# A change to a kernel

A Trainium2 kernel in Tile. Each change is traced through the code before it is run; then its result is given, and at the end why.

## The inputs

From the reference program:

~~~python
D_MODEL = 1024
BATCH = 1
SEQ = 256
DEPTH = 2
CHUNK = 64
N_A_LAYERS = DEPTH // 2
N_B_LAYERS = DEPTH - N_A_LAYERS
A_HEADS = 8
A_KEY_DIM = 128
A_VAL_DIM = D_MODEL // A_HEADS
A_FORGET_DIM = A_HEADS * A_KEY_DIM
A_IN_DIM = 2 * A_FORGET_DIM + 2 * D_MODEL
B_HEADS = 16
B_HEAD_DIM = D_MODEL // B_HEADS
B_DIM = B_HEADS * B_HEAD_DIM
B_PAST_CHUNKS = 8
B_BAND = (B_PAST_CHUNKS + 1) * CHUNK
REL_CLIP = 256
N_REL = REL_CLIP + CHUNK
FFN_DIM = -(-8 * D_MODEL // (3 * 256)) * 256
NORM_EPS = 1e-6
N_MOD = 6
MASK_VALUE = -1e30
MIN_FORGET = 1e-30
DEPTH_2 = 1
MEM_LEN = 256
EPS = 1e-6
HEAD_DIM = 64
ATTN_WIDTH = D_MODEL // 2
ATTN_Q_HEADS = ATTN_WIDTH // HEAD_DIM
ATTN_KV_HEADS = 2
ATTN_REP = ATTN_Q_HEADS // ATTN_KV_HEADS
KV_WIDTH = ATTN_KV_HEADS * HEAD_DIM
WINDOW = 128
ATTN_BLOCK = 128
SGU_WIDTH = D_MODEL - ATTN_WIDTH
SGU_GROUP_DIM = 64
SGU_GROUPS = SGU_WIDTH // SGU_GROUP_DIM
SGU_CHUNK = 128
IN_WIDTH = ATTN_WIDTH + 2 * KV_WIDTH + 2 * SGU_WIDTH
X_HEADS = 4
def setup_inputs(seed=0):
    out = dict(first_inputs(seed))
    for name, value in second_inputs(seed + 1).items():
        if name != "x":
            out[name + "_2"] = value
    return out
def setup_inputs(seed=0):
    import zlib
    import numpy as np
    out = dict(_drawn_inputs(seed))
    spreads = {}
    factors = {'norm_mix': 2.833,
     'a_out_norm': 3.177,
     'kv_norm': 8.0,
     'q_norm_2': 2.971,
     'attn_sinks_2': 3.686,
     'sgu_norm_2': 5.084,
     'norm_cross_2': 8.0,
     'norm_mem_2': 6.437,
     'cq_norm_2': 8.0,
     'ck_norm_2': 8.0,
     'norm_ffn_2': 8.0}
    for name, (base, spread) in spreads.items():
        noise = np.random.default_rng([zlib.crc32(name.encode()), seed]).standard_normal(out[name].shape)
        drawn = base * np.exp(spread * noise) if base else spread * noise
        out[name] = __import__('jax').numpy.asarray(drawn.astype(out[name].dtype))
    for name, factor in factors.items():
        out[name] = (out[name] * factor).astype(out[name].dtype)
    return out
~~~

## The kernel

This version passes the check below. Parts that the changes do not touch are left out, as marked.

~~~python
from collections import deque
from contextlib import ExitStack
from functools import partial
from itertools import chain, islice
import numpy as np
import concourse.bass as bass
import concourse.tile as tile
from concourse import mybir
from concourse.bass import ds
from concourse.masks import make_identity
F32 = mybir.dt.float32
F32R = mybir.dt.float32r
# ... lines 13 to 18 left out
PSUM = bass.MemoryType.PSUM
DRAM = bass.MemoryType.DRAM
P = 128
D = 1024
T = 256
KC = D // P
FFN = 2816
EPS = 1e-6
NEG = -1e30
NE = 32
# ... lines 29 to 34 stand in the diff
XB = 2
TB = 3
RL = 8
RA = 0.75
SEQ = ("rss", "srs", "srrs", "srs")
CAP = 64
COLS = {}
_n = 0
for _name, _w in [("nm0", 8), ("nf0", 8), ("nm1", 8), ("nf1", 8), ("kvn", 8), ("lb", 8), ("modb", 112),
# ... lines 44 to 68 left out
    before = i < j
# ... lines 70 to 76 left out
for _name, _w in [("masks", 192), ("before", 128), ("upto", 128), ("win", 256), ("iota", 257), ("two", 128)]:
    KOFF[_name] = (_n, _w)
    _n += _w
def build(tc, A, out, dbg=None):
    with ExitStack() as ctx:
        _build(ctx, tc, tc.nc, A, out, dbg or {})
def _build(ctx, tc, nc, A, out, dbg):
    cp = ctx.enter_context(tc.tile_pool(name="const", bufs=1))
# ... lines 85 to 91 stand in the diff
    gp = dense.enter_context(tc.tile_pool(name="dense", bufs=1))
    side = ctx.enter_context(ExitStack())
    sp = side.enter_context(tc.tile_pool(name="side", bufs=1, side="right"))
    def tap(name, ap):
        if name in dbg:
            nc.sync.dma_start(dbg[name], ap)
    h = cp.tile([P, KC, T], F32, name="h")
    crow = sp.tile([P, D], F32, tag="mt", name="crow", bufs=2)[0:1]
    nc.sync.dma_start(crow, A["rows"][:, ROWS["c"][0]:ROWS["c"][0] + D])
    for i in range(4):
        nc.sync.dma_start(h[:, 2 * i:2 * i + 2, :], A["xT"][i * 256:i * 256 + 256].rearrange("(k p) t -> p k t", p=P))
    cols = cp.tile([P, NCOL], F32, name="cols")
    nc.sync.dma_start(cols, A["cols"])
# ... lines 105 to 121 left out
    def kconst(pool, name):
        o, w = KOFF[name]
        t = pool.tile([P, w], F32, name="k_" + name)
        nc.sync.dma_start(t, A["consts"][:, o:o + w])
        return t
    def row(pool, name):
        o, w = ROWS[name]
        t = pool.tile([P, w], F32, name="row_" + name)
        src = A["rows"]
# ... lines 131 to 134 left out
    def uid(s):
        ctr[0] += 1
        return f"{s}{ctr[0]}"
# ... lines 138 to 143 left out
    def wtile(src, k=KC, n=512):
        src = src if isinstance(src, list) else [src]
        m = 2048 // n
        chunks = []
        for i in range(0, k, m):
            t = wslot(n)
            c = min(m, k - i)
            o = 0
            for x in src:
                wd = x.shape[-1]
                nc.sync.dma_start(t[:, :c, o:o + wd], x[i * P:(i + c) * P].rearrange("(k p) n -> p k n", p=P))
                o += wd
            chunks += [t[:, j, :] for j in range(c)]
        return chunks
    def split(raw, w=512, keep=lambda i: i):
        hi = gp.tile([P, w], F32R, tag="whi", name=uid("whi"), bufs=4)
        lo = gp.tile([P, w], F32R, tag="wlo", name=uid("wlo"), bufs=4)
        keep(nc.scalar.activation(hi, raw, AF.Copy))
        keep(nc.vector.tensor_sub(lo, raw, hi.bitcast(F32)))
        return hi, lo
    def mm3(o, lh, ll, rh, rl, first, last):
# ... lines 165 to 173 stand in the diff
    def pause(n):
        late.extend([lambda: None] * n)
    def flush():
        while late:
            late.popleft()()
    def tick():
        if late:
            late.popleft()()
        rate[1] += rate[0]
        while rate[1] >= 1 and rows_:
            rate[1] -= 1
            rows_.popleft()[1]()
        if not rows_:
            rate[1] = 0
    def steps_t(w, u, ps, n=512, ks=range(KC)):
        for i, k in enumerate(ks):
            hi, lo = split(w[k], n)
            for j in range(n // P):
                s = slice(j * P, (j + 1) * P)
                mm3(ps[j // 2][:, j % 2, :], hi[:, s], lo[:, s], u[0][:, k, :], u[1][:, k, :],
                    i == 0 and j % 2 == 0, i == KC - 1)
            tick()
            yield
    def steps_n(w, u, ps, n=512):
        for k in range(KC):
# ... lines 199 to 202 left out
            tick()
            yield
    def gemm_t(w, u, n=512, pool=None, ks=range(KC)):
        ps = [bank(pool) for _ in range(n // 256)]
        for _ in steps_t(w, u, ps, n, ks):
            pass
        return ps
    def flat2(pool=None):
        return [bank(pool).rearrange("p a b -> p (a b)") for _ in range(2)]
    def gemm_n(w, u, n=512, pool=None):
        ps = flat2(pool)
        for _ in steps_n(w, u, ps, n):
            pass
# ... lines 216 to 220 left out
    def inv_rms(ss, n, w=T, eps=0, pool=None):
        r, v, t = ((pool or tp_[0]).tile([P, w], F32, tag=f"rms_{x}{w}", name=uid(x), bufs=2 if x == "r" else 1) for x in "rvt")
        nc.scalar.activation(r, ss, AF.Ln, scale=1.0 / n, bias=epsc[:, eps:eps + 1])
        nc.scalar.activation(r, r, AF.Exp, scale=-0.5)
        nc.scalar.activation(v, ss, AF.Identity, scale=1.0 / n, bias=epsc[:, eps:eps + 1])
# ... lines 226 to 233 left out
    def sum_squares(src, scale=None, pool=pm, tag="mm"):
        ss = pool.tile([P, T], F32, tag=tag, name=uid("ss"))
        for kk in range(4):
            sq = tp_[0].tile([P, 2, T], F32, tag="sq", name=uid("sq"), bufs=2)
            if scale is None:
# ... lines 239 to 249 left out
    def put_u(u, k, src, gain, r, shift=None, keep=lambda i: i):
# ... lines 251 to 253 left out
        if shift is None:
            nc.scalar.activation(hi, t, AF.Copy)
            nc.vector.tensor_sub(lo, t, hi.bitcast(F32))
        else:
            keep(nc.scalar.activation(hi, t, AF.Identity, bias=shift))
# ... lines 259 to 272 left out
    for i in range(2):
        ps = bank(pa).rearrange("p a b -> p (a b)")
# ... lines 275 to 280 left out
    def mod_queue(g, gain=None):
        def one(j):
            w = sp.tile([P, D], F32, tag="mt", name=uid("mt"), bufs=2)
            nc.sync.dma_start(w, A["modT"][g, j * P:(j + 1) * P, :])
# ... lines 285 to 289 left out
    def mod_need(g):
        while any(x == g for x, _ in rows_):
            rows_.popleft()[1]()
    def mod_bias(g):
        o, _ = COLS["modb"]
        return cols[:, o + g * 8:o + g * 8 + 8]
    def mod_done(g, gain=None):
        nc.vector.tensor_add(modc[:, g, :], modr[:, g, :], mod_bias(g))
        if gain is not None:
            nc.vector.scalar_tensor_tensor(modc[:, g, :], modc[:, g, :], 1.0, colblk(gain), op0=ALU.add, op1=ALU.mult)
    def mcol(g):
        return lambda k: modc[:, g, k:k + 1]
    def residual(kk, ps, gate=None):
        if gate is None:
            nc.vector.tensor_add(hpair(kk), ps, hpair(kk))
        else:
            for k2 in range(2):
                k = 2 * kk + k2
                nc.vector.scalar_tensor_tensor(h[:, k, :], ps[:, k2, :], gate(k), h[:, k, :], op0=ALU.mult, op1=ALU.add)
    def out_proj(name, u, gate=None, done=None):
        for half in range(2):
            ps = gemm_t(wtile(A[name][:, half * 512:(half + 1) * 512]), u, pool=pa)
            for i in range(2):
                residual(2 * half + i, ps[i], gate)
            if done:
                done(half)
# ... lines 316 to 323 left out
    def mem_prepare():
        m = []
        for i in range(2):
            m.append(sp.tile([P, 4, T], F32, tag="mt", name=uid("mt"), bufs=2))
            nc.sync.dma_start(m[i], A["memT"][i * 512:i * 512 + 512].rearrange("(k p) t -> p k t", p=P))
        r = inv_rms(sum_squares(lambda kk: m[kk // 2][:, 2 * (kk % 2):2 * (kk % 2) + 2, :], None, pb, "bg"), D)
        for k in range(KC):
            late.append(partial(put_u, um, k, m[k // 4][:, k % 4, :], col("nmem", k), r))
    def mem_weight(name, c, pool=pb):
        w = sp.tile([P, KC, T], F32, tag="fw", name=uid("fw"))
# ... lines 334 to 345 stand in the diff
        for c in range(2):
            nc.tensor.matmul(ss, ones, sq[:, c * T:(c + 1) * T], start=c == 0, stop=c == 1)
        r = inv_rms(ss, 256)
        for c in range(2):
            nc.vector.scalar_tensor_tensor(e[:, c, :], e[:, c, :], col("ckn", c), r, op0=ALU.mult, op1=ALU.mult)
        nc.sync.dma_start(memk_d[:, 2 * hd:2 * hd + 2, :], e)
    def mem_v(c, pool=pb):
        w, ps, e = mem_weight("w_cv", c, pool)
# ... lines 354 to 366 left out
    ss = pm.tile([P, T], F32, tag="mm", name=uid("ss"))
# ... lines 368 to 373 left out
    fps = [[bank(pa) for _ in range(2)] for _ in range(2)]
    qps = [[bank(), bank()], [bank(), bank(pb)]]
# ... lines 376 to 378 left out
    parts = deque()
    def u_row(k):
        wm = wslot(D)
        for g in range(2):
            nc.sync.dma_start(wm[:, g, :], A["modT"][g, k * P:k * P + P, :])
        ws[k] = wslot(2048)
        nc.sync.dma_start(ws[k][:, 0, :], A["a_w_in"][k * P:k * P + P, 0:2048])
        one = slice(k, k + 1)
        mod_row(wm[:, 0, :], 0, k, keep)
        yield
        mod_row(wm[:, 1, :], 1, k, keep)
        yield
        keep(nc.scalar.activation(modc[:, 0, one], modr[:, 0, one], AF.Identity, bias=mod_bias(0)[:, one]))
        keep(nc.scalar.activation(modc[:, 1, one], modr[:, 1, one], AF.Identity, scale=col("nm0", k), bias=gb[:, one]))
        yield
        t = gp.tile([P, T], F32, tag="ut", name=uid("ut"), bufs=2)
        keep(nc.vector.scalar_tensor_tensor(t, h[:, k, :], mcol(1)(k), r, op0=ALU.mult, op1=ALU.mult))
        keep(nc.scalar.activation(u[0][:, k, :], t, AF.Identity, bias=mcol(0)(k)))
        yield
        keep(nc.vector.scalar_tensor_tensor(u[1][:, k, :], t, mcol(0)(k), u[0][:, k, :].bitcast(F32), op0=ALU.add, op1=ALU.subtract))
        yield
    def w_split(n):
# ... lines 401 to 405 left out
        yield
        keep(nc.vector.tensor_sub(lo, raw, hi.bitcast(F32)))
        yield
    for _ in chain(islice(row_ := u_row(0), 3), w_split(0), row_, w_split(1), w_split(2)):
        pass
    for n in range(4 * KC):
# ... lines 412 to 415 left out
        for c in SEQ[b]:
            next(row_ if c == "r" else sp_, None)
        hi, lo = parts.popleft()
        ps = (fps + qps)[n % 4]
# ... lines 420 to 422 left out
    with tc.tile_pool(name="hgrn", bufs=1, reuse_waits="tile") as hp:
# ... lines 424 to 443 left out
        def a_in(c):
            return wtile(A["a_w_in"][:, c * 512:(c + 1) * 512])
# ... lines 446 to 451 left out
        def f_head(hd, fast):
            if fast:
                nc.vector.tensor_scalar(kd[:, hd, :], f[:, hd, :], nomlb[:, hd:hd + 1], omlb[:, hd:hd + 1], op0=ALU.mult, op1=ALU.add)
            else:
                nc.scalar.activation(kd[:, hd, :], f[:, hd, :], AF.Identity, scale=nomlb[:, hd:hd + 1], bias=omlb[:, hd:hd + 1])
            nc.vector.tensor_scalar(f[:, hd, :], f[:, hd, :], omlb[:, hd:hd + 1], lb[:, hd:hd + 1], op0=ALU.mult, op1=ALU.add)
# ... lines 458 to 476 left out
        def blocks(hf):
            for j in range(4):
                for tt in range(2):
                    for bl in range(4):
                        yield j, tt, bl, 4 * hf + j, slice(tt * P + bl * 32, tt * P + bl * 32 + 32)
        def level(lv, hf):
            ah = at[:, 4 * hf:4 * hf + 4]
            if lv == 1:
                ps = bank().rearrange("p a (b c) -> p (a b) c", c=64)
                ps = ps.rearrange("p n (two c) -> p n two c", two=2)
                for j, tt, bl, hd, t in blocks(hf):
                    nc.tensor.matmul(ps[bl * 32:bl * 32 + 32, 2 * j + tt, :, :], kd[:, hd, t], qx[:, :, hd, t],
# ... lines 489 to 491 left out
            elif lv <= 16:
                ps = pm.tile([P, 8, 32], F32, tag="mm", name=uid("lv"))
                for j, tt, bl, hd, t in blocks(hf):
                    nc.tensor.matmul(ps[bl * 32:bl * 32 + 32, 2 * j + tt, :], kd[:, hd, t], qx[:, 1, hd, t],
# ... lines 496 to 502 left out
            elif lv == 32:
                ps = pm.tile([P, 4, 2, 32], F32, tag="mm", name=uid("l32"))
# ... lines 505 to 512 left out
            elif lv == 64:
                ps = pm.tile([P, 4, 2, 64], F32, tag="mm", name=uid("l64"))
# ... lines 515 to 519 left out
            else:
                ps = pm.tile([P, 4, P], F32, tag="mm", name=uid("l128"))
# ... lines 522 to 525 left out
        def v_steps(c):
            ps = flat2(pa)
            yield from steps_n(a_in(c), u, ps)
            for tt in range(2):
                nc.scalar.activation(v[:, tt, (c - 4) * 512:(c - 4) * 512 + 512], ps[tt], AF.Copy)
        def g_steps(c):
            ps = flat2(pa)
            yield from steps_n(a_in(c), u, ps)
# ... lines 534 to 536 left out
        fill = chain(v_steps(4), v_steps(5), g_steps(6), g_steps(7))
        for hf in range(2):
            for i in range(2):
                f_out(hf, i, fps[hf])
        next(fill)
        for hf in range(2):
# ... lines 543 to 545 left out
            next(fill)
            for i in range(2):
                q_out(hf, i, qps[hf])
            next(fill)
        for lv in (1, 2, 4, 8, 16, 32, 64, 128):
# ... lines 551 to 554 left out
            for hf in range(2):
# ... lines 556 to 558 left out
                next(fill, None)
                next(fill, None)
        for _ in fill:
            pass
        rate[0] = 0.75
        tap("v", v)
        table()
        oT = new_u()
        for hf in range(2):
# ... lines 568 to 574 stand in the diff
                    vs = slice(hd * P, hd * P + P)
                    nc.tensor.matmul(po[:, j, :], at[:, hd, tt, :], v[:, 0, vs], start=True, stop=tt == 0)
                    if tt == 1:
                        nc.tensor.matmul(po[:, j, :], at[:, hd, 2, :], v[:, 1, vs], start=False, stop=True)
                    sq = hp.tile([P, P], F32, tag="osq", name=uid("osq"), bufs=2)
                    nc.scalar.activation(sq, po[:, j, :], AF.Square, accum_out=ss[:, 4 * tt + j:4 * tt + j + 1])
            r = inv_rms(ss, P, 8, pool=gs)
            for tt in range(2):
                t = hp.tile([P, 4, P], F32, tag="ot", name=uid("ot"), bufs=2)
                for j in range(4):
                    hd = 4 * hf + j
                    nc.vector.scalar_tensor_tensor(t[:, j, :], pos[tt][:, j, :], r[:, 4 * tt + j:4 * tt + j + 1],
                                                   g[:, tt, hd * P:hd * P + P], op0=ALU.mult, op1=ALU.mult)
                tp = pm.tile([P, 4, P], F32, tag="mm", name=uid("tp"))
# ... lines 589 to 591 left out
                nc.scalar.activation(oT[0][o], tp, AF.Copy, scale=col("aon"))
                nc.vector.scalar_tensor_tensor(oT[1][o], tp, col("aon"), oT[0][o].bitcast(F32), op0=ALU.mult, op1=ALU.subtract)
        mem_v(0)
        mod_need(2)
        out_proj("a_w_out", oT, mcol(2))
    mod_need(4)
    tap("hm0", h)
    def ffn(layer, shift, scale, gate, filler):
        u = new_u()
        norm([(mcol(scale), mcol(shift), u)])
        filler()
        win, wout = A["ffn_w_in"][layer], A["ffn_w_out"][layer]
        with tc.tile_pool(name=f"ffn{layer}", bufs=2, reuse_waits="tile") as fp, \
                tc.tile_pool(name=f"fw{layer}", bufs=6, reuse_waits="tile") as fw:
            slots[:] = [fw] * 6 + [wp] * 6
            wcount[0] = 0
            acc = [bank(pa) for _ in range(4)]
            def second(bk, wo, hh, hl):
                for f2, half in ((0, 0), (1, 0), (0, 1), (1, 1)) if bk == 10 else ((0, 0), (0, 1), (1, 0), (1, 1)):
                        fc = bk * 2 + f2
                        hi, lo = split(wo[(bk % 2) * 2 + f2][:, half * 512:half * 512 + 512])
                        for j in range(4):
                            sl = slice(j * P, j * P + P)
                            mm3(acc[2 * half + j // 2][:, j % 2, :], hi[:, sl], lo[:, sl], hh[:, f2, :], hl[:, f2, :],
                                fc == 0 and j % 2 == 0, fc == 21)
                        tick()
            prev = None
            for bk in range(11):
                w = wtile([win[:, bk * 256:bk * 256 + 256], win[:, FFN + bk * 256:FFN + bk * 256 + 256]])
                if bk % 2 == 0:
                    nf = 4 if bk < 10 else 2
                    wo = wtile(wout[bk * 256:bk * 256 + nf * P, :], nf, D)
                ps = gemm_t(w, u)
                if prev is not None:
# ... lines 626 to 632 left out
                prev = (bk, wo, hh, hl)
# ... lines 634 to 636 left out
            for kk in range(4):
                residual(kk, acc[kk], mcol(gate))
# ... lines 639 to 645 left out
    def probabilities(ps, s, nk, nmax, sums, j):
        nc.scalar.activation(s[:, :nk], s[:, :nk], AF.Exp, bias=nmax[:, j:j + 1], accum_out=sums[:, j:j + 1])
    with tc.tile_pool(name="band", bufs=1, reuse_waits="tile") as bp:
# ... lines 649 to 651 left out
        for k in range(KC):
            put_u(u, k, h[:, k, :], mcol(13)(k), r, mcol(12)(k))
            pause(1 if k else 6)
            late.append(partial(put_u, u1, k, h[:, k, :], mcol(7)(k), r, mcol(6)(k)))
# ... lines 656 to 659 left out
        kT = bp.tile([P, 8, T], F32, name="kT")
        qz = bp.tile([P, 16, T], F32, name="qz")
        v = bp.tile([P, 2, D], F32, name="v1")
        nc.gpsimd.memset(qz[64:128, 0::2, :], 0.0)
        nc.gpsimd.memset(qz[0:64, 1::2, :], 0.0)
        def k_out(c, i, ps):
            nc.scalar.activation(kT[:, 4 * c + 2 * i:4 * c + 2 * i + 2, :], ps[i], AF.Copy)
        def v_out(c, tt, ps):
            nc.scalar.activation(v[:, tt, c * 512:c * 512 + 512], ps[tt], AF.Copy)
        def q_out(c, i, ps):
            h0 = 8 * c + 4 * i
            for e in range(2):
                rows = slice(64 * e, 64 * e + 64)
                nc.scalar.activation(qz[rows, h0 + e:h0 + 4:2, :], ps[i][rows], AF.Copy, scale=0.125)
        for c in range(2):
            ps = gemm_n(wtile(A["kv_w"][:, D + c * 512:D + c * 512 + 512]), u, pool=pa)
            late.extendleft([partial(v_out, c, tt, ps) for tt in range(2)])
        for c in range(2):
            ps = gemm_t(wtile(A["kv_w"][:, c * 512:c * 512 + 512]), u, pool=pa)
            late.extendleft([partial(k_out, c, i, ps) for i in range(2)])
        flush()
        for c in range(2):
            ps = gemm_t(wtile(A["b_w_q"][:, c * 512:c * 512 + 512]), u1, pool=pa)
# ... lines 683 to 693 stand in the diff
                hd = 2 * j + e
# ... lines 695 to 714 stand in the diff
                vs = slice((2 * j + e) * 64, (2 * j + e) * 64 + 64)
                ptp = pm.tile([P, 3, P], F32, tag="mm", name=uid("pt"))
# ... lines 717 to 723 stand in the diff
                    nc.scalar.activation(pT, ptp, AF.Copy)
                nc.tensor.matmul(po[rows, :], v[:, 0, vs], pT[:, 0:2, :].rearrange("p a b -> p (a b)"),
# ... lines 726 to 733 stand in the diff
    ffn(1, 9, 10, 11, lambda: mem_k(1))
    tap("hf1", h)
    with tc.tile_pool(name="blk2", bufs=1, reuse_waits="tile") as bp:
        sgun = row(bp, "sgun")
        sink = row(bp, "sink")
        win = kconst(bp, "win")
        upto = kconst(bp, "upto")
        two = kconst(bp, "two")
# ... lines 742 to 745 left out
        mem_k(2)
        qz = bp.tile([P, 8, T], F32, name="qz2")
        nc.gpsimd.memset(qz[64:128, 0::2, :], 0.0)
        nc.gpsimd.memset(qz[0:64, 1::2, :], 0.0)
        kT = bp.tile([P, T], F32, name="kT2")
# ... lines 751 to 756 left out
        nc.sync.dma_start(sw, A["sgu_wT"].rearrange("g j i -> j g i"))
        sb = bp.tile([P, 4, P], F32, name="sb")
        for e in range(2):
            src = A["sgu_b"]
            nc.sync.dma_start(sb[64 * e:64 * e + 64], bass.AP(tensor=src.tensor, offset=src.offset + e * P,
                                                              ap=[[0, 64], [2 * P, 4], [1, P]]))
        def q_out(i, ps):
            sq = squares(ps[i])
            ss = pm.tile([P, 512], F32, tag="mm", name=uid("ss"))
            nc.tensor.matmul(ss, two, sq, start=True, stop=True)
            r = inv_rms(ss, 64, 512, pool=bp)
            for e in range(2):
                rows = slice(64 * e, 64 * e + 64)
                nc.vector.scalar_tensor_tensor(qz[rows, 4 * i + e:4 * i + 4:2, :], ps[i][rows], qn8[rows, :],
                                               r[rows, :].rearrange("p (a b) -> p a b", a=2), op0=ALU.mult, op1=ALU.mult)
        def kv_out(ps):
            sq = squares(ps[:, 0, :], T)
            ss = pb.tile([P, T], F32, tag="bg", name=uid("ss"))
# ... lines 775 to 778 left out
            nc.vector.scalar_tensor_tensor(kT, ps[:, 0, :], col("kn"), r, op0=ALU.mult, op1=ALU.mult)
            tp = pm.tile([P, 2, P], F32, tag="mm", name=uid("vt"))
# ... lines 781 to 783 left out
        def x1_update():
            r1 = inv_rms(sum_squares(hpair), D, pool=bp)
            yield
            for k in range(KC):
                nc.vector.scalar_tensor_tensor(h[:, k, :], h[:, k, :], col("fin", k), r1, op0=ALU.mult, op1=ALU.mult)
                yield
        def ug_steps():
            w = wtile(A["w_in"][:, 1024:1536])
            pt, pn = bank(pa), bank(pa)
            for k in range(KC):
# ... lines 794 to 800 left out
                tick()
                yield
            nc.scalar.activation(uT[:, 2:4, :], pt, AF.Copy)
            nc.scalar.activation(g[:, :, 0:256], pn, AF.Copy)
            w = wtile(A["w_in"][:, 1536:1792], KC, 256)
            pn = bank(pb)
            for k in range(KC):
# ... lines 808 to 811 left out
                tick()
                yield
            png.append(pn)
        def pair(j):
            mx = small("mx2", 24, bufs=4)
            ss_ = []
            for e in range(2):
                hd = 2 * j + e
                ps = bank()
                for tt in range(2):
                    nk = P * (tt + 1)
                    nc.tensor.matmul(ps[:, tt, :nk], qz[:, hd, tt * P:tt * P + P], kT[:, :nk], start=True, stop=True)
                    s = bp.tile([P, T], F32, tag="s", name=uid("s"), bufs=8)
                    nc.vector.tensor_tensor_reduce(s[:, :nk], ps[:, tt, :nk], win[:, T - nk:], 1.0, -3e38,
                                                   op0=ALU.add, op1=ALU.max, accum_out=mx[:, 2 * e + tt:2 * e + tt + 1])
                    ss_.append((s, nk))
                sk = sink[:, j + 4 * e:j + 4 * e + 1]
                nc.vector.tensor_scalar(mx[:, 4 + 2 * e:6 + 2 * e], mx[:, 2 * e:2 * e + 2], sk, -1.0, op0=ALU.max, op1=ALU.mult)
                nc.vector.tensor_scalar(mx[:, 16 + 2 * e:18 + 2 * e], mx[:, 4 + 2 * e:6 + 2 * e], sk, None, op0=ALU.add)
            yield
            nc.scalar.activation(mx[:, 20:24], mx[:, 16:20], AF.Exp)
            for i, (s, nk) in enumerate(ss_):
                nc.scalar.activation(s[:, :nk], s[:, :nk], AF.Exp, bias=mx[:, 4 + i:5 + i], accum_out=mx[:, 8 + i:9 + i])
            nc.vector.tensor_add(mx[:, 8:12], mx[:, 8:12], mx[:, 20:24])
            nc.vector.reciprocal(mx[:, 12:16], mx[:, 8:12])
            for i, (s, nk) in enumerate(ss_):
                nc.vector.tensor_scalar_mul(s[:, :nk], s[:, :nk], mx[:, 12 + i:13 + i])
            yield
            po = poa[j // 2][:, j % 2, :]
            for e in range(2):
                rows = slice(64 * e, 64 * e + 64)
                ptp = pm.tile([P, 3, P], F32, tag="mm", name=uid("pt"))
                nc.tensor.transpose(ptp[:, 0, :], ss_[2 * e][0][:, 0:P], ident)
                nc.tensor.transpose(ptp[:, 1, :], ss_[2 * e + 1][0][:, 0:P], ident)
                nc.tensor.transpose(ptp[:, 2, :], ss_[2 * e + 1][0][:, P:T], ident)
                pT = bp.tile([P, 3, P], F32, tag="pT", name=uid("pT"), bufs=3)
                if e:
                    nc.vector.tensor_copy(pT, ptp)
                else:
                    nc.scalar.activation(pT, ptp, AF.Copy)
                vs = slice(64 * e, 64 * e + 64)
                nc.tensor.matmul(po[rows, :], v[:, 0, vs], pT[:, 0:2, :].rearrange("p a b -> p (a b)"),
                                 start=j % 2 == 0, stop=False, skip_group_check=True)
                nc.tensor.matmul(po[rows, P:], v[:, 1, vs], pT[:, 2, :], start=False, stop=True, skip_group_check=True)
            yield
        def gating():
# ... lines 858 to 866 left out
            yield
            ssb = pb.tile([P, T], F32, tag="bg", name=uid("ss"))
            for pp in range(2):
                ps = bank()
# ... lines 871 to 885 left out
                yield
# ... lines 887 to 889 left out
            yield
        ps = gemm_t(wtile(A["w_in"][:, 0:512]), u, pool=pa)
        late += [partial(q_out, i, ps) for i in range(2)]
        nc.vector.tensor_mul(sw, sw, upto[:, None, :].to_broadcast([P, 8, P]))
        ps = gemm_t(wtile(A["w_in"][:, 512:1024]), u, pool=pa)
# ... lines 895 to 898 left out
        fill = ug_steps()
        def fills(n):
            for _ in range(n):
                next(fill, None)
        fills(3)
        x1 = x1_update()
        next(x1)
        pairs = [pair(j) for j in range(4)]
        poa = None
        for step, n in enumerate((1, 2, 2, 2, 1, 0)):
            if step == 2:
                poa = [bank(pa) for _ in range(2)]
            for j in range(4):
                if 0 <= step - j < 3:
                    next(pairs[j])
            fills(n)
        sg = bp.tile([P, 4, T], F32, name="sg2")
        ssa = pm.tile([P, T], F32, tag="mm", name=uid("ss"))
# ... lines 917 to 922 left out
        mem_v(3, pm)
# ... lines 924 to 931 left out
        next(gate_steps)
# ... lines 933 to 935 left out
        for half in range(2):
            ps = [bank(pa) for _ in range(2)]
            halves.append((ps, steps_t(wtile(A["w_out"][:, half * 512:half * 512 + 512]), u, ps)))
        for i in range(8):
            next(halves[i // 4][1])
            if i >= 5:
                next(gate_steps, None)
            next(x1, None)
        for half in range(2):
            for _ in halves[half][1]:
                pass
            for i in range(2):
                residual(2 * half + i, halves[half][0][i])
    tap("x2", h)
    if True:
        u = new_u()
        norm([(lambda k: col("ncr", k), None, u)])
        mem_k(3)
        mkv = []
        def load_head(hd):
            if hd < 4:
                mkv.append([bp.tile([P, 2, T], F32, tag=x, name=uid(x), bufs=2) for x in ("mk", "mv")])
                nc.sync.dma_start(mkv[hd][0], memk_d[:, 2 * hd:2 * hd + 2, :])
                nc.sync.dma_start(mkv[hd][1], memv_d[:, :, hd * 256:hd * 256 + 256])
        side.close()
        mc = ctx.enter_context(tc.tile_pool(name="moe_c", bufs=1, side="right", reuse_waits="tile"))
        before = kconst(mc, "before")
        iota = kconst(mc, "iota")
        rw = ctx.enter_context(tc.tile_pool(name="moe_r", bufs=NR, side="right", reuse_waits="tile"))
        wr = rw.tile([P, KC, 256], F32, tag="w", name="wr")[:, :, 0:40]
        nc.sync.dma_start(wr, A["wr"].rearrange("(k p) n -> p k n", p=P))
        nc.vector.tensor_mul(wr, wr, colblk("nf2")[:, :, None].to_broadcast([P, KC, 40]))
        cross = ctx.enter_context(ExitStack())
        bp = cross.enter_context(tc.tile_pool(name="cross", bufs=1, side="right", reuse_waits="tile"))
# ... lines 970 to 974 left out
        def q_out(hd, ps):
            sq = squares(ps)
            ss = pm.tile([P, T], F32, tag="mm", name=uid("ss"))
# ... lines 978 to 980 left out
            for c in range(2):
                nc.vector.scalar_tensor_tensor(cqT[:, 2 * hd + c, :], ps[:, c, :], cq16[:, c:c + 1], r,
                                               op0=ALU.mult, op1=ALU.mult)
        def head(hd):
            mx = small("mx3", 8, bufs=4)
            ss_ = []
            for tt in range(2):
                ps = pm.tile([P, T], F32, tag="mm", name=uid("s"))
                for c in range(2):
                    nc.tensor.matmul(ps, cqT[:, 2 * hd + c, tt * P:tt * P + P], mkv[hd][0][:, c, :], start=c == 0, stop=c == 1)
                s = bp.tile([P, T], F32, tag="s", name=uid("s"), bufs=4)
                nc.vector.tensor_reduce(mx[:, tt:tt + 1], ps, AX.X, ALU.max, negate=True)
                nc.scalar.activation(s, ps, AF.Exp, bias=mx[:, tt:tt + 1], accum_out=mx[:, 2 + tt:3 + tt])
# ... lines 994 to 997 left out
            yield
            ptp = bank()
# ... lines 1000 to 1002 left out
            pT = bp.tile([P, 2, T], F32, tag="pT", name=uid("pT"), bufs=2)
            nc.scalar.activation(pT, ptp, AF.Copy)
            yield
            po = bank()
            for c in range(2):
                for kt in range(2):
                    nc.tensor.matmul(po[:, c, :], mkv[hd][1][:, kt, c * P:c * P + P], pT[:, kt, :],
                                     start=kt == 0, stop=kt == 1)
            put_hl(oT[0][:, 2 * hd:2 * hd + 2, :], oT[1][:, 2 * hd:2 * hd + 2, :], po)
            load_head(hd + 2)
            yield
        heads = [head(hd) for hd in range(4)]
        def go(hd):
            return lambda: next(heads[hd])
        ps = gemm_t(wtile(A["w_cq"][:, 0:512]), u, pool=pa)
        late += [partial(q_out, i, ps[i]) for i in range(2)]
        late += [lambda: None] * CP + [go(0), lambda: None, go(0)]
        ps = gemm_t(wtile(A["w_cq"][:, 512:1024]), u, pool=pa)
        flush()
        oT = new_u()
        co = []
        for half in range(2):
            acc = [bank(pa) for _ in range(2)]
            co.append((acc, steps_t(wtile(A["w_co"][:, half * 512:half * 512 + 512]), oT, acc)))
        for x in CSEQ:
# ... lines 1028 to 1031 left out
            elif x == "x":
                next(co[0][1])
            elif x == "y":
                next(co[1][1])
            else:
                next(heads[int(x)])
        cross.close()
        cw = ctx.enter_context(tc.tile_pool(name="moe_x", bufs=3, side="right", reuse_waits="tile"))
        lg = bank(pb).rearrange("p a b -> p (a b)")[:, 0:80].rearrange("p (t e) -> p t e", t=2)
        rows = {}
        ssn = small("ssn", 4, bufs=1)
        def logits(k, keep=lambda i: i):
            for tt in range(2):
# ... lines 1045 to 1052 stand in the diff
            nc.scalar.activation(sq, ps, AF.Square, accum_out=ssn[:, 2 * half + tt:2 * half + tt + 1])
            rows[half, tt] = ps
        for _ in range(4):
            next(co[0][1])
        next(co[0][1], None)
        for i in range(2):
            residual(i, co[0][0][i])
        next(co[1][1])
        late += [partial(token_rows, 0, tt) for tt in range(2)] + [partial(logits, k) for k in range(4)]
        for _ in co[1][1]:
            pass
        for i in range(2):
            residual(2 + i, co[1][0][i])
# ... lines 1066 to 1068 left out
        for tt in range(2):
# ... lines 1070 to 1074 left out
    with tc.tile_pool(name="moe_w", bufs=NL, reuse_waits="tile") as lw, \
            tc.tile_pool(name="moe", bufs=1, reuse_waits="tile") as bp:
# ... lines 1077 to 1081 left out
        for tt in range(2):
# ... lines 1083 to 1090 left out
        for tt in range(2):
            nc.vector.max(tl[:, tt], loc[:, tt])
            nc.vector.max_index(lidx[:, tt], tl[:, tt], loc[:, tt])
        ex = small("ex", 4, bufs=1).rearrange("p (t e) -> p t e", t=2)
        nc.vector.scalar_tensor_tensor(ex, gi.to_broadcast([P, 2, 2]), 8.0, lidx[:, :, 0:2], op0=ALU.mult, op1=ALU.add)
        o12 = bp.tile([P, 2, 2, NE], F32, name="o12")
        nc.vector.tensor_tensor(o12, iota[:, None, None, 0:NE].to_broadcast([P, 2, 2, NE]),
                                ex[:, :, :, None].to_broadcast([P, 2, 2, NE]), op=ALU.is_equal)
# ... lines 1099 to 1105 stand in the diff
            gsel = bp.tile([P, 2, 2, CAP], F32, tag="gsel", name=uid("gsel"))
            for tt in range(2):
                nc.vector.tensor_tensor(gsel[:, tt], rk[:, tt, es, None].to_broadcast([P, 2, CAP]),
                                        iota[:, None, places].to_broadcast([P, 2, CAP]), op=ALU.is_equal)
            return gsel
        nc.vector.scalar_tensor_tensor(rk, rps[:, 0:2, :], 1.0, oh, op0=ALU.add, op1=ALU.mult)
        gsel = select(slice(0, 2))
        xg = [bp.tile([P, 2, 512], F32, name=f"xg{half}") for half in range(2)]
        for half in range(2):
            for tt in range(2):
                nc.scalar.activation(xg[half][:, tt, :], rows[half, tt], AF.Copy, scale=rn[:, tt:tt + 1])
# ... lines 1117 to 1119 left out
        for tt in range(2):
            nc.scalar.activation(eg[:, tt], lg[:, tt, 0:4], AF.Exp, scale=rn[:, tt:tt + 1], bias=gt[:, 0, tt:tt + 1],
# ... lines 1122 to 1130 left out
        nc.vector.tensor_mul(gt[:, 7, :], gt[:, 7, :], gt[:, 2, :])
        gw = bp.tile([P, 2, NE], F32, name="gw")
        for tt in range(2):
            nc.vector.tensor_scalar_mul(o12[:, tt, 0, :], o12[:, tt, 0, :], gt[:, 6, tt:tt + 1])
            nc.vector.scalar_tensor_tensor(gw[:, tt, :], o12[:, tt, 1, :], gt[:, 7, tt:tt + 1], o12[:, tt, 0, :],
                                           op0=ALU.mult, op1=ALU.add)
        tap("gw", gw)
        def gather(gsel, keep=lambda i: i):
# ... lines 1139 to 1145 stand in the diff
                nc.scalar.activation(xe[k // 4][:, k % 4, :], ps, AF.Copy, scale=col("nf2", k))
                yield
        def load_pair(src, last=False):
            w = {}
            for nm in ("w1", "w3"):
                for kh in range(2):
                    for e in range(2):
                        t = wslot(512)
# ... lines 1154 to 1156 left out
            for half in range(2):
                ts = [wslot(512) for _ in range(2)]
                parts = 2 if last and half else 1
                n = 512 // parts
                for o in range(0, 512, n):
                    for e in range(2):
                        c0 = half * 512 + o
                        nc.sync.dma_start(ts[e][:, :, o:o + n], src("w2", e)[:, c0:c0 + n].rearrange("(k p) n -> p k n", p=P))
                for e in range(2):
                    for c in range(4):
                        w["w2", e, half, c] = ts[e][:, c, :]
            return w
        def hidden(w, xe, feed=None, keep=lambda i: i):
            hps = [pm.tile([P, 512], F32, tag="mm", name=uid("h")) for _ in range(2)]
            for i, nm in enumerate(("w1", "w3")):
                for k in range(KC):
                    for e in range(2):
                        keep(nc.tensor.matmul(hps[i][e * 64:e * 64 + 64, :], xe[k][:, e * 64:e * 64 + 64],
                                              w[nm, e, k], start=k == 0, stop=k == KC - 1))
                    if feed:
                        next(feed, None)
# ... lines 1178 to 1183 left out
        def outputs(w, hs, scat, done=None):
            tp = pm.tile([P, 4, P], F32, tag="mm", name=uid("ht"))
# ... lines 1186 to 1189 left out
            for half in range(2):
                n = 256 if done and half else 512
                for o in range(0, 512, n):
                    yp = pm.tile([P, 512], F32, tag="mm", name=uid("y"))
                    for c in range(4):
                        for e in range(2):
                            nc.tensor.matmul(yp[e * 64:e * 64 + 64, :n], hT[:, c, e * 64:e * 64 + 64],
                                             w["w2", e, half, c][:, o:o + n], start=c == 0, stop=c == 3)
                    ys = bp.tile([P, 512], F32, tag="t", name=uid("ys"), bufs=TB)
                    nc.scalar.activation(ys[:, :n], yp[:, :n], AF.Copy)
                    for i in range(n // 256):
                        kk = 2 * half + o // 256 + i
                        ap = bank(pa)
                        for k2 in range(2):
                            nc.tensor.matmul(ap[:, k2, :], ys[:, i * 256 + k2 * P:i * 256 + k2 * P + P], scat, start=True, stop=True)
                        residual(kk, ap)
                        if done:
                            done(kk)
        def scatter_matrix(gsel, e0):
            gwt = bp.tile([P, 2, 2, CAP], F32, tag="gwt", name=uid("gwt"), bufs=1)
            tp = pm.tile([P, T], F32, tag="mm", name=uid("st"))
# ... lines 1211 to 1219 left out
        def whole(feed):
            xe = next(feed)
            for _ in feed:
                pass
            return xe
        feed = gather(gsel, keep)
        xe = next(feed)
        for _ in range(GL):
            next(feed)
        sc = None
        for e0 in range(0, NE, 2):
            last = e0 == NE - 2
            w = load_pair(lambda nm, e: A[nm][e0 + e], last)
            hps = hidden(w, xe, feed, *([keep] if e0 == 0 else []))
            hs = gated(hps)
            if e0 == 0:
                sc = scatter_matrix(gsel, slice(0, 2))
            scat = sc
            if not last:
                gsel = select(slice(e0 + 2, e0 + 4))
                feed = gather(gsel)
                xe = whole(feed)
# ... lines 1242 to 1248 stand in the diff
        cnti = bp.tile([P, 1], I32, name="cnti")
        nc.vector.tensor_copy(cnti, cnt[:, 0:1])
        most = nc.values_load(cnti[0:1, 0:1], min_val=0, max_val=T)
        with tc.If(most > CAP):
            with tc.For_i(CAP, T, CAP) as r0:
                with tc.For_i(0, NE, 2) as e0:
                    gsel = select(ds(e0, 2), ds(r0 + 1, CAP))
                    xe = whole(gather(gsel))
                    wcount[0] = 0
                    w = load_pair(lambda nm, e: A[nm][ds(e0 + e, 1)].rearrange("o k n -> (o k) n"))
                    sc = scatter_matrix(gsel, ds(e0, 2))
                    outputs(w, gated(hidden(w, xe)), sc)
            for kk in range(4):
                write(kk)
def arrange(inputs):
# ... lines 1264 to 1266 left out
    pair = np.concatenate([np.concatenate([np.arange(64) + 64 * j, np.arange(64) + 64 * (j + 4)]) for j in range(4)])
    vec = {"nm0": g["norm_mix"][0], "nf0": g["norm_ffn"][0], "nm1": g["norm_mix"][1], "nf1": g["norm_ffn"][1],
# ... lines 1269 to 1271 left out
           "ona": g["out_norm_attn_2"][pair], "ons": g["out_norm_sgu_2"], "ncr": g["norm_cross_2"],
# ... lines 1273 to 1282 left out
    for n in ("a_w_in", "a_w_out", "b_w_q", "b_w_o"):
# ... lines 1284 to 1287 left out
    a["w_in"] = np.ascontiguousarray(np.concatenate([wi[:, pair], wi[:, 512:]], 1))
    wo = g["w_out_2"]
    a["w_out"] = np.ascontiguousarray(np.concatenate([wo[pair], wo[512:]]))
# ... lines 1291 to 1294 left out
    a["wr"] = np.ascontiguousarray(np.concatenate(
        [g["w_router_group_2"], g["w_router_group_2"], g["w_router_expert_2"].transpose(1, 0, 2).reshape(D, NE),
        ], 1))
    return a
def kernel(**inputs):
# ... lines 1300 to 1303 left out
    A = {n: nc.dram_tensor("in_" + n, a.shape, mybir.dt.from_np(a.dtype), kind="ExternalInput").ap()
         for n, a in arrays.items()}
    o = nc.dram_tensor("out_y", (D, T), F32, kind="ExternalOutput").ap()
    with tile.TileContext(nc) as tc:
        build(tc, A, o)
    r = run_bass_kernel_spmd(nc, [{"in_" + n: a for n, a in arrays.items()}], core_ids=[0])
    return np.ascontiguousarray(r.results[0]["out_y"].T)[None]
~~~

## The check

Each version is built for the chip and then run in the instruction-level simulator with its race detector on. The run must end, and the outputs must be finite and agree with the reference within bounds. A version can fail by a data race, a semaphore race, a deadlock, NaN or inf, wrong values, a read of memory that it has not written, or a refusal by the build. The simulator fills memory that was never written with NaN and refuses most reads of bytes that still belong to an earlier tile. Tile gives a tile its slot at its first write; tiles of one tag take their slots in the order in which the code first writes them, while other ready work may be reordered; a deadlock over slots is found when the kernel is built.

## Change 1, to the kernel above

~~~diff
--- before.py
+++ after.py
@@ -29,6 +29,10 @@
 NR = 9
 NL = 3
 MP = 2
+SB = 12
+PB = 2
+AS = 4
+FS = (0, 2, 2, 2, 2, 2, 2, 2, 2, 2)
 GL = 2
 CP = 2
 CSEQ = "p1q0x1x21yyx3xy2y233"
@@ -85,7 +89,7 @@
     gs = ctx.enter_context(tc.tile_pool(name="stats", bufs=1))
     wp = ctx.enter_context(tc.tile_pool(name="weights", bufs=6))
     pm = ctx.enter_context(tc.tile_pool(name="mm", bufs=3, space=PSUM))
-    pa = ctx.enter_context(tc.tile_pool(name="acc", bufs=4, space=PSUM))
+    pa = ctx.enter_context(tc.tile_pool(name="acc", bufs=1, space=PSUM))
     pb = ctx.enter_context(tc.tile_pool(name="bg", bufs=1, space=PSUM))
     dp = ctx.enter_context(tc.tile_pool(name="dram", bufs=1, space=DRAM))
     dense = ctx.enter_context(ExitStack())
@@ -165,9 +169,15 @@
         nc.tensor.matmul(o, lh, rh, start=first, stop=False, skip_group_check=True)
         nc.tensor.matmul(o, lh, rl, start=False, stop=False, skip_group_check=True)
         nc.tensor.matmul(o, ll, rh, start=False, stop=last, skip_group_check=True)
+    ring = deque(range(4))
+    def acc_bank(shape):
+        ring.rotate(-1)
+        return pa.tile(shape, F32, tag=f"acc{ring[-1]}", name=uid("acc"))
     def bank(pool=None):
         pool = pool or pm
-        return pool.tile([P, 2, T], F32, tag={pm: "mm", pa: "acc", pb: "bg"}[pool], name=uid("ps"))
+        if pool is pa:
+            return acc_bank([P, 2, T])
+        return pool.tile([P, 2, T], F32, tag={pm: "mm", pb: "bg"}[pool], name=uid("ps"))
     rows_ = deque()
     rate = [0.0, 0.0]
     late = deque()
@@ -334,12 +344,16 @@
         nc.sync.dma_start(w, A[name][:, c * 256:c * 256 + 256].rearrange("(k p) n -> p k n", p=P))
         return w, bank(pool), sp.tile([P, 2, T], F32, tag="fe", name=uid("fe"))
     def mem_k(hd):
+        for _ in mem_k_steps(hd):
+            pass
+    def mem_k_steps(hd):
         w, ps, e = mem_weight("w_ck", hd)
         for k in range(KC):
             hi, lo = split(w[:, k, :], 256)
             for j in range(2):
                 s = slice(j * P, (j + 1) * P)
                 mm3(ps[:, j, :], hi[:, s], lo[:, s], um[0][:, k, :], um[1][:, k, :], k == 0 and j == 0, k == KC - 1)
+            yield
         nc.scalar.activation(e, ps, AF.Copy)
         sq = squares(e)
         ss = pb.tile([P, T], F32, tag="bg", name=uid("ss"))
@@ -568,7 +582,7 @@
             ss = small("oss", 8)
             pos = []
             for tt in range(2):
-                po = (pa if hf else pm).tile([P, 4, P], F32, tag="acc" if hf else "mm", name=uid("po"))
+                po = acc_bank([P, 4, P]) if hf else pm.tile([P, 4, P], F32, tag="mm", name=uid("po"))
                 pos.append(po)
                 for j in range(4):
                     hd = 4 * hf + j
@@ -683,11 +697,7 @@
             late.extendleft([partial(q_out, c, i, ps) for i in range(2)])
         flush()
         oT = new_u()
-        for j in range(8):
-            if j == 3:
-                mem_k(0)
-            for _ in range(2):
-                tick()
+        def pair(j):
             mx = small("mx", 16, bufs=4)
             ss_ = []
             for e in range(2):
@@ -695,20 +705,22 @@
                 bias = bp.tile([P, T], F32, tag="bias", name=uid("bias"), bufs=3)
                 nc.sync.dma_start(bias, A["relb"][hd])
                 nc.gpsimd.memset(bias[0:64, 192:256], NEG)
+                ps = bank(pa)
                 for tt in range(2):
                     nk = P * (tt + 1)
-                    ps = pa.tile([P, T], F32, tag="acc", name=uid("s"))
-                    nc.tensor.matmul(ps[:, :nk], qz[:, hd, tt * P:tt * P + P], kT[:, j, :nk], start=True, stop=True)
-                    s = bp.tile([P, T], F32, tag="s", name=uid("s"), bufs=10)
-                    nc.vector.tensor_tensor_reduce(s[:, :nk], ps[:, :nk], bias[:, T - nk:], 1.0, -3e38,
+                    nc.tensor.matmul(ps[:, tt, :nk], qz[:, hd, tt * P:tt * P + P], kT[:, j, :nk], start=True, stop=True)
+                    s = bp.tile([P, T], F32, tag="s", name=uid("s"), bufs=SB)
+                    nc.vector.tensor_tensor_reduce(s[:, :nk], ps[:, tt, :nk], bias[:, T - nk:], 1.0, -3e38,
                                                    op0=ALU.add, op1=ALU.max, accum_out=mx[:, 2 * e + tt:2 * e + tt + 1])
                     ss_.append((s, nk))
             nc.vector.tensor_scalar_mul(mx[:, 4:8], mx[:, 0:4], -1.0)
+            yield
             for i, (s, nk) in enumerate(ss_):
                 nc.scalar.activation(s[:, :nk], s[:, :nk], AF.Exp, bias=mx[:, 4 + i:5 + i], accum_out=mx[:, 8 + i:9 + i])
             nc.vector.reciprocal(mx[:, 12:16], mx[:, 8:12])
             for i, (s, nk) in enumerate(ss_):
                 nc.vector.tensor_scalar_mul(s[:, :nk], s[:, :nk], mx[:, 12 + i:13 + i])
+            yield
             po = pm.tile([P, T], F32, tag="mm", name=uid("po"))
             for e in range(2):
                 rows = slice(64 * e, 64 * e + 64)
@@ -717,7 +729,7 @@
                 nc.tensor.transpose(ptp[:, 0, :], ss_[2 * e][0][:, 0:P], ident)
                 nc.tensor.transpose(ptp[:, 1, :], ss_[2 * e + 1][0][:, 0:P], ident)
                 nc.tensor.transpose(ptp[:, 2, :], ss_[2 * e + 1][0][:, P:T], ident)
-                pT = bp.tile([P, 3, P], F32, tag="pT", name=uid("pT"), bufs=3)
+                pT = bp.tile([P, 3, P], F32, tag="pT", name=uid("pT"), bufs=PB)
                 if e:
                     nc.vector.tensor_copy(pT, ptp)
                 else:
@@ -726,8 +738,35 @@
                                  start=True, stop=False, skip_group_check=True)
                 nc.tensor.matmul(po[rows, P:], v[:, 1, vs], pT[:, 2, :], start=False, stop=True, skip_group_check=True)
             put_hl(oT[0][:, j, :], oT[1][:, j, :], po)
+            yield
+        pairs = [pair(j) for j in range(8)]
+        fill = mem_k_steps(0)
+        acc0 = None
+        for step, n in enumerate(FS):
+            for _ in range(2):
+                tick()
+            for j in range(8):
+                if 0 <= step - j < 3:
+                    next(pairs[j])
+            for _ in range(n):
+                if acc0 is None and step >= AS:
+                    wo = [wtile(A["b_w_o"][:, half * 512:half * 512 + 512]) for half in range(2)]
+                    acc0 = [bank(pa) for _ in range(2)]
+                    held = [ring.pop(), ring.pop()]
+                    fill = chain(fill, steps_t(wo[0], oT, acc0))
+                next(fill, None)
+        for _ in fill:
+            pass
+        ring.extend(held)
+        ring.rotate(2)
         mod_need(8)
-        out_proj("b_w_o", oT, mcol(8))
+        for i in range(2):
+            residual(i, acc0[i], mcol(8))
+        acc1 = [bank(pa) for _ in range(2)]
+        for _ in steps_t(wo[1], oT, acc1):
+            pass
+        for i in range(2):
+            residual(2 + i, acc1[i], mcol(8))
     mod_need(10)
     tap("hm1", h)
     mod_queue(11)
@@ -1045,8 +1084,7 @@
                 keep(nc.tensor.matmul(lg[:, tt, :], h[:, k, tt * P:tt * P + P], wr[:, k, :], start=k == 0 and tt == 0,
                                       stop=k == KC - 1, skip_group_check=True))
         def token_rows(half, tt):
-            pool = pa if half else pm
-            ps = pool.tile([P, 512], F32, tag="acc" if half else "mm", name=uid("xg"))
+            ps = acc_bank([P, 512]) if half else pm.tile([P, 512], F32, tag="mm", name=uid("xg"))
             for k in range(4):
                 nc.tensor.transpose(ps[:, k * P:k * P + P], h[:, 4 * half + k, tt * P:tt * P + P], ident)
             sq = gp.tile([P, 512], F32, tag="sq", name=uid("sq"), bufs=2)
@@ -1099,7 +1137,7 @@
         oh = bp.tile([P, 2, NE], F32, name="oh")
         nc.vector.tensor_add(oh, o12[:, :, 0, :], o12[:, :, 1, :])
         rk = bp.tile([P, 2, NE], F32, name="rk")
-        rps = pa.tile([P, 3, NE], F32, tag="acc", name=uid("rk"))
+        rps = acc_bank([P, 3, NE])
         nc.tensor.matmul(rps[:, 0:2, :], before, oh, start=True, stop=False, skip_group_check=True)
         nc.tensor.matmul(rps[:, 1, :], ones, oh[:, 0, :], start=False, stop=True, skip_group_check=True)
         def select(es, places=slice(1, CAP + 1)):
@@ -1139,7 +1177,7 @@
             xe = [bp.tile([P, 4, P], F32, tag="xe", name=uid("xe"), bufs=XB) for _ in range(2)]
             yield [x[:, k, :] for x in xe for k in range(4)]
             for k in range(KC):
-                ps = pa.tile([P, P], F32, tag="acc", name=uid("xe"))
+                ps = acc_bank([P, P])
                 for tt in range(2):
                     keep(nc.tensor.matmul(ps, xg[k // 4][:, tt, k % 4 * P:k % 4 * P + P],
                                           gsel[:, tt].rearrange("p e s -> p (e s)"), start=tt == 0, stop=tt == 1))
@@ -1242,7 +1280,7 @@
                 sc = scatter_matrix(gsel, slice(e0 + 2, e0 + 4))
             outputs(w, hs, scat, write if last else None)
         cnt = small("cnt", 8, F32, 1)
-        cps = pa.tile([P, NE], F32, tag="acc", name=uid("cn"))
+        cps = acc_bank([P, NE])
         nc.tensor.matmul(cps, ones, oh[:, 0, :], start=True, stop=False)
         nc.tensor.matmul(cps, ones, oh[:, 1, :], start=False, stop=True)
         nc.vector.tensor_reduce(cnt[:, 0:1], cps, AX.X, ALU.max)
~~~

### Trace

1. The hunks, in order.
 - Constants `SB = 12`, `PB = 2`, `AS = 4` and a ten-entry `FS` are added.
 - Pool `pa` goes from `bufs=4` to `bufs=1`.
 - `ring`, `acc_bank` and a new branch in `bank` appear, giving tags `acc0` to `acc3`.
 - `mem_k` becomes a wrapper over the generator `mem_k_steps`, which yields once per k.
 - `po` of the first block takes `acc_bank([P, 4, P])` when `hf` is 1.
 - The band loop becomes the generator `pair(j)`. It has three stages, one `bank(pa)` per `e`, tag `s` with 12 slots and tag `pT` with 2.
 - A scheduler over `FS` interleaves `pairs` with `fill`, and `out_proj("b_w_o", ...)` is unrolled around `acc0`, `held` and `acc1`.
 - `token_rows`, `rps`, the gather `ps` and `cps` move to `acc_bank`.

2. PSUM space. `pm` keeps 3 banks and `pb` keeps 1. `pa` now has four tags of one slot each, which is 4 banks. The total is 8 banks per partition, the whole of PSUM. The shapes `[P, 4, P]`, `[P, 2, T]` and `[P, 512]` are 2048 bytes per partition, exactly one bank, and the smaller ones fit in it. This closes.

3. The ring by hand. It starts as [0,1,2,3]. The first call rotates by -1 to [1,2,3,0] and takes `ring[-1]` = 0; the next calls give 1, 2, 3 and 0 again. The rotation visits the four tags in turn. Each tag waits for its own earlier tile to be released. This order closes as long as no long-lived tile is lapped.

4. Is a long-lived tile lapped? `ffn` takes four accumulators and holds them while `gemm_t(w, u)` uses `pm`, so no ring call falls between on the printed lines. In the first block `v_steps` takes two banks at a time beside `fps`, which holds two; its evacuating activations follow its own eight k steps. For the tail, `token_rows(1, tt)` takes two banks that are read later by `xg`, while `rps` takes one more and each gather step another. The `xg` activations are written ahead of `gather`, so a lapping gather waits only for reads already issued. No cycle appears on the printed lines; some of these lines are left out.

5. `held` by hand. After `acc0 = [bank(pa) for _ in range(2)]` the last two entries of the ring are the two tags just given. Two `ring.pop()` calls remove exactly those, the later one first. The ring then has two tags, and each later `pair` takes two banks, one per `e`. Each bank is read by `tensor_tensor_reduce` in the same stage, so it frees promptly. `ring.extend(held)` followed by `ring.rotate(2)` places the held tags in front, so `acc1` receives them. Its tiles are written after `residual(i, acc0[i], mcol(8))` reads them. No deadlock follows here.

6. Score writes into one bank. Both `tt` matmuls of one `e` now share a bank, with `start=True` on each, into columns 0 to 127 of `ps[:, 0, :]` and 0 to 255 of `ps[:, 1, :]`. The Trainium skill's PSUM page says a starting matmul clears written-bits over the whole bank without touching data. Neither group accumulates further, so `ps[:, 0, :128]` keeps its values. The page's warning about two engines on one bank is met because Tile serialises same-bank pairs within a tensor. This closes.

7. Slots of tag `s`. A pair writes four `s` tiles in stage 1 and last reads them in stage 3. At step 3, pair 3's stage 1 is needed while pairs 2 and 1 are alive; pair 0 finished at step 2. However, within a step `j` ascends, so the oldest pair's stage 3 precedes the newest pair's stage 1 only if its index is lower, which it is. Three pairs times four is 12, equal to `SB`. This closes. `mx` with 4 buffers covers three live pairs if `small` rotates per tag as its arguments suggest; its body is left out.

8. Growth in SBUF: `s` gains two tiles of 1024 bytes and `pT` loses one of 1536 bytes per partition, a net 512 bytes. The full sum cannot be formed from the printed lines.

9. The scheduler against `oT`. Question: does `steps_t(wo[0], oT, acc0)` read a block `oT[...][:, k, :]` only after `put_hl(oT[0][:, j, :], oT[1][:, j, :], po)` for j = k? The writer is the third stage of `pair(j)`. By `if 0 <= step - j < 3`, that stage runs at step j + 2: pair 0 at step 2, pair 4 at step 6, pair 7 at step 9.

10. Counting the reader. `mem_k_steps(0)` yields 8 times, as `yield` stands inside `for k in range(KC)`. `FS` gives 0 calls at step 0 and 2 at each of steps 1 to 9.
 - Calls 1 to 8 fall on steps 1 to 4 and consume the eight yields. At step 4 `acc0 is None and step >= AS` holds, and `fill` becomes the chain without spending a call.
 - Call 9, at step 5, runs the tail of `mem_k_steps` and passes straight into `steps_t` up to its first yield, k = 0. Call 10 is k = 1.
 - Step 6 gives k = 2 and 3. Step 7 gives k = 4 and 5. Step 8 gives k = 6 and 7.

11. Comparing reader and writer. At step 5 pairs 0 to 3 are complete, and k = 0, 1 are read. At step 7 pair 5 completes before the fills, and k = 5 is read. At step 8 pair 6 completes, and k = 6 is read by call 15. Call 16 then issues `mm3(..., u[0][:, k, :], u[1][:, k, :], ...)` with k = 7. Pair 7 is at that moment only through stage 2, since 8 - 7 = 1. Its `put_hl` into `oT[0][:, 7, :]` and `oT[1][:, 7, :]` is written in the code at step 9, after the read.

12. Does anything order it anyway? Tile derives dependencies from the access history in code order. The matmuls of k = 7 have no earlier write of block 7 of this `oT` to depend on, and the later `put_hl` becomes a write that waits for the read. Nothing else writes that block: `oT = new_u()` only obtains the tile, and every other pair writes its own j. The slot is already given at pair 0's write, so the read hits bytes never written under this tile. They are the previous occupant's data or NaN.

13. The second half, `steps_t(wo[1], oT, acc1)`, runs after all pairs and reads a complete `oT`. The premature read is confined to the first half's k = 7.

14. Weighing. The banks, the ring, `held` and the slot count of `s` hold up on the printed lines. The read of `oT[...][:, 7, :]` one step early follows from fixed Python order and is independent of scheduling, so it is certain on every schedule. The simulator refuses bytes of an earlier tile, or the read meets unwritten memory, before any final comparison. The expected failure is a read of memory not yet written under that tile.

Verdict before the run: it reads memory that it has not written, or goes out of bounds (chance of passing: 4 in 100).

### Result

The version read memory that it had not written, or went out of bounds.

~~~text
RuntimeError: Attempt to read data for sbuf tensor uh965_5846 (id: 909) accessed memory that's potentially conflicting with
  - uh784_4894 (line 258, 
~~~

## Trying a fix

Step 11 found this fault. `uh965_5846` is likely the hi half of the band's `oT`, read at k = 7; `uh784_4894` is the earlier tile. Line 258 belongs to `uh784_4894`, in left-out code; the message is cut there. One fewer call at step 8 of `FS` supplies the missing order.

~~~diff
--- before.py
+++ after.py
@@ -33,5 +33,5 @@
 PB = 2
 AS = 4
-FS = (0, 2, 2, 2, 2, 2, 2, 2, 2, 2)
+FS = (0, 2, 2, 2, 2, 2, 2, 2, 1, 2)
 GL = 2
 CP = 2
~~~

Step 8 now spends only call 15, which reads k = 6 after pair 6. Call 16 falls in step 9, after pair 7 has run `put_hl`, so k = 7 has a writer in code order. No tile, slot or bank is added, and the ring order is unchanged. The remaining risk is a later fault that the stopped run never reached, in left-out lines or in the moved tail banks; the build had already accepted the slots. Chance of passing: 88 in 100.

The patched version passed the check.

The run confirms that the moved call removes the refused read, and shows no later fault in the simulator; the patched version was not run on a chip. It cures the order. It gives up one call at step 8, where k = 7 stood right after pair 7's second stage. By the same count `AS = 6` would also mend it, by putting k = 6 and 7 at step 9 (not run). Which tile `uh965` is stays a guess at the left-out `new_u`.

## Why change 1 failed

Tile takes dependencies from the access history in code order, so a write written later in the code cannot serve an earlier read. Before the change, `out_proj("b_w_o", oT, mcol(8))` stood after the whole loop over `j`, so every block was written before any was read. A chip would be harmed: by the code, stale bytes would enter `acc0` and, through `residual`, `h` (not run).

The trace in hindsight. The verdict before the run was right, and by the real cause. Steps 10 to 12 decided it.

One step is false. Step 4 says of the first block "beside `fps`, which holds two"; `fps = [[bank(pa) for _ in range(2)] for _ in range(2)]` takes four banks of `pa`. That does not touch the finding.

Step 7 rested on the unseen body of `small`, step 12 on the unseen `new_u`, and step 4 on left-out lines. The result settles step 12's "previous occupant's data or NaN": it was an earlier tile's memory. That the patched version passed with the same ring, `held` and slot counts closes those doubts for the build and the simulator.

To carry over. When a generator that consumes a tile's blocks is interleaved with the stages that write them by a table of counts, number the calls and check for every block that its write stands in the code before its read.
